# A change to a kernel

A Trainium2 kernel in raw Bass. Each change is traced through the code before it is run; then its result is given, and at the end why.

## The inputs

From the reference program:

~~~python
D_MODEL = 1024
BATCH = 1
SEQ = 512
DEPTH = 2
GLA_HEADS = 4
GLA_DK = 64
GLA_DV = 128
GLA_RANK = 16
GLA_TAU = 16.0
GLA_CHUNK = 64
DIFF_HEADS = 4
DIFF_DH = 64
DIFF_DV = 2 * DIFF_DH
Q_BLOCK = 128
A_QK = GLA_HEADS * GLA_DK
A_V = GLA_HEADS * GLA_DV
B_QK = DIFF_HEADS * 2 * DIFF_DH
B_V = DIFF_HEADS * DIFF_DV
EVEN_IN = 2 * A_QK + 2 * A_V + GLA_RANK + 2 * B_QK + B_V
EVEN_MIX = A_V + B_V
DIL_PATTERNS = ((128, 1), (512, 4), (2048, 16))
DIL_GROUPS = 3
DIL_HEADS = 4
DIL_DH = 128
ODD_IN = DIL_GROUPS * 3 * DIL_HEADS * DIL_DH
ODD_MIX = DIL_HEADS * DIL_DH
D_FF = 2816
CONV_W = 3
EPS = 1e-6
N_EVEN = (DEPTH + 1) // 2
N_ODD = DEPTH // 2
GRID_W = 64
CTX_LEN = 256
HEAD_DIM = 64
ATTN_WIDTH = D_MODEL // 2
N_Q_HEADS = ATTN_WIDTH // HEAD_DIM
N_KV_HEADS = 2
Q_GROUP = N_Q_HEADS // N_KV_HEADS
KV_WIDTH = N_KV_HEADS * HEAD_DIM
ATTN_SCALE = HEAD_DIM ** -0.5
ROPE_THETA = 10000.0
POOL_WINDOWS = (2, 4, 8, 16)
POOL_WIDTH = D_MODEL - ATTN_WIDTH
CHUNK = 128
N_MOD = 9
def setup_inputs(seed=0):
    out = dict(first_inputs(seed))
    for name, value in second_inputs(seed + 1).items():
        if name != "x":
            out[name + "_2"] = value
    return out
def setup_inputs(seed=0):
    import zlib
    import numpy as np
    out = dict(_drawn_inputs(seed))
    spreads = {}
    factors = {'norm_ffn': 2.999,
     'ev_b_a': 2.961,
     'ev_gla_gain': 6.311,
     'ev_dq_gain': 4.566,
     'ev_dk_gain': 4.969,
     'ev_lq1': 6.184,
     'ev_lk1': 8.0,
     'ev_diff_gain': 4.793,
     'od_q_gain': 8.0,
     'od_k_gain': 8.0,
     'ffn_conv_b': 6.192,
     'ctx_2': 8.0,
     'c_ctx_2': 4.253,
     'b_mod_2': 5.589,
     'norm_g_2': 3.245,
     'qk_norm_g_2': 8.0,
     'pool_scale_2': 8.0,
     'v_norm_g_2': 21.575,
     'b_sp_2': 31.081,
     'ev_lq2': 8.0,
     'ev_lk2': 8.0}
    for name, (base, spread) in spreads.items():
        noise = np.random.default_rng([zlib.crc32(name.encode()), seed]).standard_normal(out[name].shape)
        drawn = base * np.exp(spread * noise) if base else spread * noise
        out[name] = __import__('jax').numpy.asarray(drawn.astype(out[name].dtype))
    for name, factor in factors.items():
        out[name] = (out[name] * factor).astype(out[name].dtype)
    return out
~~~

## The kernel

This version passes the check below. Parts that the changes do not touch are left out, as marked.

~~~python
from contextlib import ExitStack
import numpy as np
import concourse.bass as bass
from concourse import mybir
F32 = mybir.dt.float32
F32R = mybir.dt.float32r
U32 = mybir.dt.uint32
ALU = mybir.AluOpType
ACT = mybir.ActivationFunctionType
AX_X = mybir.AxisListType.X
P = 128
D = 1024
DC = D // P
S = 512
TT = S // P
CTX = 256
FF = 2816
FC = FF // P
# ... lines 19 to 22 left out
N_MOD = 9
DIL = (1, 4, 16)
POOL_WINDOWS = (2, 4, 8, 16)
PLAN = {}
# ... lines 27 to 45 left out
SPLIT = {}
_n = 0
for _name, _k in [("mix0", 8), ("even", 8), ("cffn0", 8), ("conv0", FC), ("mix1", 8), ("odd", 4), ("cffn1", 8),
                  ("conv1", FC), ("ctx0", 8), ("ctx_ffn", FC), ("ctx1", 8), ("m00", 8), ("ffn00", FC), ("m01", 8),
                  ("a", 8), ("m02", 8), ("ffn01", FC), ("m10", 8), ("ffn10", FC), ("m11", 8), ("c", 8), ("m12", 8),
                  ("ffn11", FC)]:
    SPLIT[_name] = (_n, _k)
    _n += _k
PC = {}
_n = 0
# ... lines 56 to 62 stand in the diff
KC_IDENT, KC_M1024, KC_M128, KC_M64, KC_CAUSAL, KC_ONES = 0, 128, 256, 384, 512, 640
NKEEP = 768
KE_GLA, KE_SCAN, NEVEN = 0, 128, 640
# ... lines 66 to 68 left out
SM_MAX, SM_SUM = 8, 12
LN_EXP_SET = 6
LAMBDA_INIT = 0.2
SILU_CH = {n: FC * i for i, n in enumerate(["conv0", "conv1", "ctx_ffn", "ffn00", "ffn01", "ffn10", "ffn11"])}
CONV_CH = {"conv0": 0, "conv1": FC}
# ... lines 74 to 80 stand in the diff
        def sb(name, shape, dt=F32):
            return es.enter_context(nc.sbuf_tensor(name, shape, dt))
        def sem(name):
            return es.enter_context(nc.semaphore(name))
        x = sb("x", [P, DC, S])
        h_hi = sb("h_hi", [P, DC, S], F32R)
        h_lo = sb("h_lo", [P, DC, S], F32R)
        raw = sb("raw", [P, 2, SLAB])
        whi = sb("whi", [P, 2, SLAB], F32R)
        wlo = sb("wlo", [P, 2, SLAB], F32R)
        stg = sb("stg", [P, 2, S])
        sq = sb("sq", [P, 2, S])
        rstd = sb("rstd", [P, 2, S])
        par = sb("par", [P, NPAR])
        kp = sb("kp", [P, NKEEP])
        modT = sb("modT", [P, 144, 2])
        modA = sb("modA", [P, 8, 8])
        gates = sb("gates", [P, 7, 8])
        kctx = sb("kctx", [P, CTX])
        vctx = sb("vctx", [P, 2, P])
# ... lines 101 to 107 stand in the diff
        mean_of = {D: kp[:, KC_M1024:KC_M1024 + P], 128: kp[:, KC_M128:KC_M128 + P], 64: kp[:, KC_M64:KC_M64 + P]}
        def scope(tensors):
            made = []
            with ExitStack() as own:
# ... lines 112 to 121 stand in the diff
            ("aq", [P, 2, S]), ("ak", [P, 2, S]), ("sag", [P, 4, S]), ("bq", [P, 4, S]), ("bk", [P, 4, S]),
            ("av", [P, TT, S]), ("bv", [P, TT, S]), ("arT", [16, S]), ("wa2", [16, 256]), ("ke", [P, NEVEN]),
            ("gt", [P, 4, S]), ("decay", [P, 2, 8]), ("attm", [P, 2, S]), ("gb", [P, 2, S]), ("kk", [P, 2, S]),
            ("kkT", [P, 2, S]), ("gst", [P, 2, 7, P])])
        _, *dtmp = scope([("below", [P, 24 * S + S + 256 + NEVEN + 4 * S + 16 + 2 * S]),
                          ("dP", [P, 2, 2 * S]), ("dW", [P, 2, S]), ("dWT", [P, 2, S])])
        oq, okk, ov, ko, ko_r, oP, oW, oWT, oo = scope([
# ... lines 129 to 137 left out
        pairs = [es.enter_context(nc.psum_tensor(f"banks{i}", [P, 2, 512], F32)) for i in range(4)]
        flat = [p_[:].rearrange("p b n -> p (b n)") for p_ in pairs]
        bank = [pairs[i // 2][:, i % 2, :] for i in range(8)]
        acc = [[bank[0], bank[1]], [bank[2], bank[3]]]
        aux = bank[4:8]
        raw_loaded = [sem("raw_loaded0"), sem("raw_loaded1")]
        whi_done = sem("whi_done")
        wlo_done = sem("wlo_done")
        wlo_pool_done = sem("wlo_pool_done")
        slab_done = sem("slab_done")
        stg_ready = sem("stg_ready")
        hi_done = sem("hi_done")
        lo_done = sem("lo_done")
        x_written = sem("x_written")
        x_loaded = sem("x_loaded")
        par_loaded = sem("par_loaded")
        stage_loaded = sem("stage_loaded")
        sq_ready = sem("sq_ready")
        stat_done = sem("stat_done")
        rstd_ready = sem("rstd_ready")
        dve_step = sem("dve_step")
        act_step = sem("act_step")
        pool_step = sem("pool_step")
        tap_done = sem("tap_done")
        center_done = sem("center_done")
# ... lines 163 to 173 stand in the diff
        def att_sems(n):
            return {k: sem(f"{n}_{k}") for k in ("scores", "negmax", "probs", "weights", "turned", "copied", "mixed",
                                                 "taken")}
        def hn_sems(n):
            return {k: sem(f"{n}_{k}") for k in ("sq", "stat", "rstd", "out")}
# ... lines 179 to 185 left out
        gla = {k: sem(f"gla_{k}") for k in ("la", "abs", "b", "eb", "kk", "turned", "copied", "kv", "state", "att",
                                            "masked", "out", "taken", "lastdiff")}
        lam_sem = {k: sem(f"lam_{k}") for k in ("prod", "sum", "exp")}
        rope = {k: sem(f"rope_{k}") for k in ("rot", "done")}
        poolm = {k: sem(f"poolm_{k}") for k in ("diff", "mixed")}
        cmix = {k: sem(f"cmix_{k}") for k in ("ss", "rs", "v", "mixed", "sv")}
# ... lines 192 to 202 left out
        def projections_taken(e, name):
            end = PLAN[name][0] + PLAN[name][1]
            e.wait_ge(whi_done, end + 2)
            e.wait_ge(wlo_done, end + 2)
        block = es.enter_context(nc.Block())
        @block.sync
        def _(sp):
            sp.dma_start(x[:], xT.rearrange("(c p) t -> p c t", p=P)).then_inc(x_loaded, 16)
            for s in range(2):
                sp.dma_start(raw[:, s, :], stream[s]).then_inc(raw_loaded[s], 16)
            def load(s, slot, at):
                sp.wait_ge(wlo_done, s - 1)
                sp.wait_ge(wlo_pool_done, s - 1)
                sp.dma_start(raw[:, slot, :], at).then_inc(raw_loaded[slot], 16)
# ... lines 217 to 225 left out
            sp.wait_ge(stg_ready, SPLIT["conv1"][0] + FC)
            sp.dma_start(cx[:], ctxT.rearrange("(c p) t -> p c t", p=P)).then_inc(ctx_loaded, 16)
# ... lines 228 to 232 left out
        def _(pe):
            mm = nc.tensor.matmul
# ... lines 235 to 240 left out
            def slab_out(s, slot, a_hi, a_lo, K, T, js=(0, 1), split0=None):
                slab_split(s)
                for kc in range(K):
                    if split0 is not None:
                        pe.wait_ge(hi_done, split0 + kc + 1)
                        pe.wait_ge(lo_done, split0 + kc + 1)
                    for j in js:
                        o = acc[slot][j][:, 0:T]
                        hi, lo = w_tile(whi, slot, kc, j), w_tile(wlo, slot, kc, j)
                        mm(o, hi, a_hi[:, kc, 0:T], start=(kc == 0), stop=False)
                        mm(o, hi, a_lo[:, kc, 0:T], start=False, stop=False)
                        last = mm(o, lo, a_hi[:, kc, 0:T], start=False, stop=(kc == K - 1))
                last.then_inc(slab_done, 1)
# ... lines 254 to 265 left out
            def slabs(s0, n, a_hi, a_lo, K, T, split0=None):
                peel = min(2, n) if split0 is not None else 0
                for i in range(peel):
                    slab_out(s0 + i, (s0 + i) % 2, a_hi, a_lo, K, T, split0=split0 if i == 0 else None)
                if (n - peel) // 2 > 1:
                    with pe.Fori(0, (n - peel) // 2) as i:
                        for j in range(2):
                            s = s0 + peel + j
                            slab_out(s + 2 * i, s % 2, a_hi, a_lo, K, T)
                    rest = s0 + peel + (n - peel) // 2 * 2
                else:
                    rest = s0 + peel
                for s in range(rest, s0 + n):
                    slab_out(s, s % 2, a_hi, a_lo, K, T)
            def stat(norm, c, T):
                n = 8 * NORM[norm] + c
                pe.wait_ge(sq_ready, n + 1)
                mm(aux[0][:, 0:T], mean_of[D], sq[:, n % 2, 0:T], start=(c == 0), stop=(c == 7)).then_inc(stat_done, 1)
            def slabs_and_stats(s0, a_hi, a_lo, K, T, norm, split0=None):
                for i in range(4):
                    slab_out(s0 + i, (s0 + i) % 2, a_hi, a_lo, K, T, split0=split0 if i == 0 else None)
# ... lines 287 to 289 left out
                        stat(norm, 2 * i - 2, TOKENS[norm])
                        stat(norm, 2 * i - 1, TOKENS[norm])
# ... lines 292 to 340 stand in the diff
                    pe.wait_ge(hn["sq"], n + 1)
                    mm(aux[n % 2][:, 0:T], mean_of[width], sq[:, n % 2, 0:T], start=True, stop=True)\
                        .then_inc(hn["stat"], 1)
            def attention(sems, n0, end, scores, nblocks, w_ap, mix):
# ... lines 345 to 438 left out
            mm(aux[2][:, 0:2], ones, small[:, 0:2], start=True, stop=True).then_inc(lam_sem["sum"], 1)
# ... lines 440 to 494 left out
            split0 = SPLIT["ctx1"][0]
            slab_split(s)
            slot = s % 2
            for kc in range(DC):
                pe.wait_ge(hi_done, split0 + kc + 1)
                pe.wait_ge(lo_done, split0 + kc + 1)
# ... lines 501 to 533 left out
            def rotate(i):
# ... lines 535 to 537 left out
                src = qa[:, i, :] if i < 4 else kall[:, CTX:]
                mm(aux[2 + i % 2][:], ka[:, KA_ROT:KA_ROT + P], src, start=True, stop=True).then_inc(rope["rot"], 1)
# ... lines 540 to 572 left out
            pe.wait_ge(stg_ready, SPLIT["a"][0] + 8)
# ... lines 574 to 594 left out
        def _(act):
            step = [0]
            def link(ins):
                step[0] += 1
                ins.then_inc(act_step, 1)
                act.wait_ge(act_step, step[0])
            A = nc.scalar.activation
            def split_next(s, i2=0):
                if s + 2 < NSLAB:
                    act.wait_ge(raw_loaded[s % 2], 16 * ((s + 2) // 2 + 1) + 8 * i2)
                    act.wait_ge(slab_done, s + 1 + i2)
                    A(whi[:, s % 2, :], raw[:, s % 2, :], ACT.Copy).then_inc(whi_done, 1)
            def square(norm, c, T):
# ... lines 608 to 611 left out
                A(sq[:, n % 2, 0:T], res[T][:, c, :], ACT.Square).then_inc(sq_ready, 1)
# ... lines 613 to 625 left out
            def inverse(name, T):
# ... lines 627 to 632 left out
                inv_rms(aux[0][:, 0:T], r, r).then_inc(rstd_ready, 1)
            hn_count = [0]
            def split_hi(n, dst, T=S):
                act.wait_ge(stg_ready, n + 1)
                A(dst, stg[:, n % 2, 0:T], ACT.Copy).then_inc(hi_done, 1)
            def head_square(n, src, T=S):
                if n >= 2:
                    act.wait_ge(hn["stat"], n - 1)
                A(sq[:, n % 2, 0:T], src, ACT.Square).then_inc(hn["sq"], 1)
            def head_inverse(n, T=S):
# ... lines 643 to 646 left out
                inv_rms(aux[n % 2][:, 0:T], r, r).then_inc(hn["rstd"], 1)
# ... lines 648 to 658 left out
            def head_norm(name, srcs, ready):
                n0 = HN[name][0]
                cnt = len(srcs)
                for i in range(cnt + 1):
                    if i < cnt:
                        ready(i)
                        head_square(n0 + i, srcs[i])
                    if i:
# ... lines 667 to 678 stand in the diff
                    b = n % 2
                    g, v = acc[slot][0][:, 0:T], acc[slot][1][:, 0:T]
                    mods = name in MOD and c >= MOD[name][0]
                    if mods:
                        cm, m0, per, q0 = MOD[name]
                        m, q = m0 + per * (c - cm), q0 + 2 * (c - cm)
                    act.wait_ge(slab_done, s + 1 + i2)
                    if kind == "conv":
                        wc = PC["conv_w"] + layer * 3 * 2 * FC
                        bc = PC["conv_b"] + layer * 2 * FC
                        act.wait_ge(stg_ready, n - 1 + i2)
                        A(cg[:, b, 0:T], g, ACT.Identity, scale=par[:, bass.ds(wc + 2 * 2 * FC + c + i2, 1)],
                          bias=par[:, bass.ds(bc + c + i2, 1)]).then_inc(center_done, 1)
                        A(cv[:, b, 0:T], v, ACT.Identity, scale=par[:, bass.ds(wc + 2 * 2 * FC + FC + c + i2, 1)],
                          bias=par[:, bass.ds(bc + FC + c + i2, 1)]).then_inc(center_done, 1)
                    else:
                        act.wait_ge(stg_ready, n - 1 + i2)
                        A(sg[:, b, 0:T], g, ACT.Silu).then_inc(silu_done, 1)
# ... lines 697 to 699 left out
                    if kind == "conv":
                        act.wait_ge(tap_done, 4 * (CONV_CH[name] + c) + 2 + 4 * i2)
                        A(sg[:, b, 0:T], cg[:, b, 0:T], ACT.Silu).then_inc(silu_done, 1)
                    act.wait_ge(stg_ready, n + 1 + i2)
                    A(dst, stg[:, b, 0:T], ACT.Copy).then_inc(hi_done, 1)
# ... lines 705 to 735 left out
            def attention(sems, n0, end, width, ncomp, scale, p_ap, wt_ap):
                def expo(n):
# ... lines 738 to 741 left out
                    for c in range(ncomp):
                        w = width(n)
                        last = A(p_ap[:, b, c * S:c * S + w], flat[b][:, c * S:c * S + w], ACT.Exp, scale=scale,
                                 bias=small[:, SM_MAX + 2 * b + c:SM_MAX + 2 * b + c + 1],
                                 accum_out=small[:, SM_SUM + 4 * b + c:SM_SUM + 4 * b + c + 1])
                    last.then_inc(sems["probs"], 1)
                def copy(n):
# ... lines 749 to 752 left out
                    A(wt_ap[:, n % 2, 0:w], flat[2][:, 0:w], ACT.Copy).then_inc(sems["copied"], 1)
                expo(n0)
                for n in range(n0, end):
                    if n + 1 < end:
                        expo(n + 1)
                    copy(n)
            def take(name, i, dst, w=S):
                s = slab_of(name, i)
                act.wait_ge(slab_done, s + 1)
                if dst is not None:
                    A(dst, acc[s % 2][0][0:dst.shape[0], 0:w], ACT.Copy)
# ... lines 764 to 773 stand in the diff
                act.wait_ge(raw_loaded[b], 16)
                A(whi[:, b, :], raw[:, b, :], ACT.Copy).then_inc(whi_done, 1)
# ... lines 776 to 779 left out
            for i in range(2):
                s = slab_of("even_in", 3 + i)
                act.wait_ge(slab_done, s + 1)
# ... lines 783 to 788 stand in the diff
                take("even_in", 5 + i, qk[:, j, :])
                head_step("qk", 2 * i, slab_of("even_in", 5 + i), [qk[:, j, :], qk[:, j + 1, :]])
            ba = PC["b_a"]
            def gla_pair(p):
# ... lines 793 to 795 left out
                link(A(gt[:, 0, :], aux[2 + p][:], ACT.Abs, bias=par[:, ba + p:ba + p + 1]))
                link(A(gt[:, 1, :], gt[:, 0, :], ACT.Exp, scale=-1.0))
                A(kk[:, p, :], gt[:, 1, :], ACT.Ln, bias=ones[:, 0:1]).then_inc(gla["abs"], 1)
# ... lines 799 to 804 left out
                A(gt[:, 3, :], gt[:, 2, :], ACT.Exp, scale=1.0 / 16).then_inc(gla["lastdiff"], 1)
# ... lines 806 to 817 left out
            for p in range(2):
                act.wait_ge(gla["turned"], p + 1)
                A(kkT[:, p, :], aux[2 + p][:], ACT.Copy).then_inc(gla["copied"], 1)
            head_norm("gla", [gt[:, j, :] for j in range(4)], ready=lambda i: act.wait_ge(gla["taken"], i + 1))
            for j in range(4):
                split_hi(SPLIT["even"][0] + j, h_hi[:, j, :])
            act.wait_ge(lam_sem["sum"], 1)
            A(small[:, 2:4], aux[2][:, 0:2], ACT.Exp).then_inc(lam_sem["exp"], 1)
            attention(sem_diff, 0, 16, lambda n: (DIFF_U[n][1] + 1) * P, 2, 0.125, dtmp[0], dtmp[2])
            head_norm("diff", [bq[:, j, :] for j in range(4)], ready=lambda i: act.wait_ge(sem_diff["taken"], i + 1))
# ... lines 828 to 834 stand in the diff
            act.wait_ge(slab_done, slab_of("odd_in0"))
            act.dma_start(ko[:], k_odd).then_inc(stage_loaded, 16)
# ... lines 837 to 866 left out
            act.dma_start(ka[:], k_a).then_inc(stage_loaded, 16)
            act.dma_start(wpool[:], pool_w.rearrange("g p n -> p g n")).then_inc(stage_loaded, 16)
# ... lines 869 to 890 left out
            act.dma_start(wsp[:], w_spT.rearrange("g q p -> q g p")).then_inc(stage_loaded, 16)
            act.dma_start(bsp[:], b_sp).then_inc(stage_loaded, 16)
# ... lines 893 to 912 left out
            A(vss[:, 8:12], vss[:, 4:8], ACT.Exp, scale=-0.5).then_inc(cmix["rs"], 1)
            act.wait_ge(cmix["rs"], 1)
            for t in range(2):
                A(vt[:, t, :], vt[:, t, :], ACT.Copy, scale=vss[:, 8 + t:9 + t]).then_inc(cmix["v"], 1)
# ... lines 917 to 922 left out
        def _(dve):
            V = nc.vector
            step = [0]
            def link(ins):
                step[0] += 1
                ins.then_inc(dve_step, 1)
                dve.wait_ge(dve_step, step[0])
            WD = SLAB - WPOOL
            def split_next(s, i2=0):
                if s + 2 < NSLAB:
                    dve.wait_ge(whi_done, s + 3 + i2)
                    dve.wait_ge(slab_done, s + 1 + i2)
# ... lines 935 to 940 left out
            def norm(name, T, scale_col, shift=None, chunks=range(8)):
                dve.wait_ge(rstd_ready, NORM[name] + 1)
                n0 = SPLIT[name][0]
                for c in chunks:
# ... lines 945 to 948 left out
                    ins = V.scalar_tensor_tensor(out=y, in0=res[T][:, c, :], scalar=scale_col(c), in1=rstd[:, RSTD_SLOT[name], 0:T],
# ... lines 950 to 955 left out
            def residual(s, r, T, gate):
                i = s[1]
                dve.wait_ge(slab_done, s[0] + i + 1)
                for j in range(2):
# ... lines 960 to 963 left out
                    if gate is None:
                        ins = V.tensor_tensor(y[:, c, :], ps, y[:, c, :], ALU.add)
                    else:
                        ins = V.scalar_tensor_tensor(out=y[:, c, :], in0=ps, scalar=gates[:, gate, c:c + 1],
# ... lines 968 to 987 stand in the diff
                    V.scalar_tensor_tensor(out=modA[:, n, :], in0=modT[:, k:k + 8, w], scalar=1.0, in1=g, op0=ALU.add,
                                           op1=ALU.mult).then_inc(small_ready, 1)
                for n, ly, j, w in halves:
                    k = 72 * ly + 8 * (3 * j + 2)
                    V.tensor_scalar(gates[:, n, :], modT[:, k:k + 8, w], 1.0 if j == 1 else 0.5, None, ALU.mult)\
                        .then_inc(small_ready, 1)
                adapted[0] += len(norms) + len(halves)
                dve.wait_ge(small_ready, 1 + adapted[0])
            def ffn(name, kind, T, layer, gate, early=None):
# ... lines 997 to 1008 stand in the diff
                        k0 = CONV_CH[name] + c
                        for h, (buf, ps) in enumerate(((cg, g), (cv, v))):
                            dve.wait_ge(center_done, 2 * k0 + h + 1 + 2 * i2)
                            for tap, sh in ((1, 1), (0, 2)):
                                if sh == 2:
                                    dve.wait_ge(tap_done, 4 * k0 + 2 * h + 1 + 4 * i2)
                                V.scalar_tensor_tensor(
                                    out=buf[:, b, sh:T], in0=ps[:, 0:T - sh],
                                    scalar=par[:, bass.ds(wc + tap * 2 * FC + h * FC + c + i2, 1)],
                                    in1=buf[:, b, sh:T], op0=ALU.mult, op1=ALU.add).then_inc(tap_done, 1)
                        split_next(s, i2)
                        dve.wait_ge(tap_done, 4 * k0 + 4 + 4 * i2)
                        right = cv[:, b, 0:T]
                    else:
                        right = v[:, 0:T]
                    dve.wait_ge(silu_done, SILU_CH[name] + c + 1 + i2)
                    dve.wait_ge(hi_done, n - 1 + i2)
                    dve.wait_ge(lo_done, n - 1 + i2)
# ... lines 1027 to 1037 stand in the diff
                    with dve.Fori(0, cnt // 2 - 1) as i:
                        for j in range(2):
                            chunk(s + 2 + j, (s + j) % 2, c0 + 2 + j, 2 * i, n0 + c0 + 2 + j)
                def round_(s, r, a=0, b=4):
                    for i in range(a, b):
                        residual((s, i), r, T, gate)
                r = ROUND[name, 0]
                up(s0, 0, 8)
# ... lines 1046 to 1060 stand in the diff
            def head_out(name, i, src, gain, dst, T=S):
                n = HN[name][0] + i
                dve.wait_ge(hn["rstd"], n + 1)
                V.scalar_tensor_tensor(out=dst, in0=src, scalar=gain, in1=rstd[:, n % 2, 0:T], op0=ALU.mult,
                                       op1=ALU.mult).then_inc(hn["out"], 1)
            def head_norm(name, srcs, gain):
                for i, src in enumerate(srcs):
                    head_out(name, i, src, gain, src)
            def attention(sems, n0, end, ncomp, scale, p_ap, w_ap, nblocks, after):
                def negmax(n):
# ... lines 1071 to 1081 left out
                    V.tensor_scalar(small[:, SM_MAX + 2 * b:SM_MAX + 2 * b + ncomp], small[:, 40:40 + ncomp], -scale, None,
                                    ALU.mult).then_inc(sems["negmax"], 1)
# ... lines 1084 to 1146 left out
            def gla_pair(p):
# ... lines 1148 to 1157 left out
                V.tensor_tensor(gt[:, 2, :].rearrange("p (n c) -> p n c", c=64),
                                g3[:, :, 63:64].to_broadcast([P, 8, 64]), g3, ALU.subtract).then_inc(gla["b"], 1)
                dve.wait_ge(gla["lastdiff"], p + 1)
                V.tensor_tensor(kk[:, p, :], ak[:, p, :], gt[:, 3, :], ALU.mult).then_inc(gla["kk"], 1)
                V.scalar_tensor_tensor(out=aq[:, p, :], in0=aq[:, p, :], scalar=0.125, in1=gt[:, 0, :],
                                       op0=ALU.mult, op1=ALU.mult).then_inc(gla["eb"], 1)
                V.tensor_tensor(ak[:, p, :], ak[:, p, :], gt[:, 1, :], ALU.mult).then_inc(gla["eb"], 1)
# ... lines 1165 to 1179 left out
            for n in range(7):
# ... lines 1181 to 1183 left out
                for hd in range(4):
# ... lines 1185 to 1188 left out
                    else:
                        ins = V.scalar_tensor_tensor(out=gst[b:b + 64, p, n, :], in0=gst[b:b + 64, p, n - 1, :],
# ... lines 1191 to 1194 left out
            for hd in range(4):
# ... lines 1196 to 1202 left out
                if hd >= 1:
                    dve.wait_ge(gla["out"], hd)
                    V.tensor_copy(gt[:, hd - 1, :], aux[2 + (hd - 1) % 2][:]).then_inc(gla["taken"], 1)
            dve.wait_ge(gla["out"], 4)
            V.tensor_copy(gt[:, 3, :], aux[3][:]).then_inc(gla["taken"], 1)
# ... lines 1208 to 1212 left out
            for j in range(4):
                stg_free(n0 + j)
                V.tensor_tensor(stg[:, (n0 + j) % 2, :], gt[:, j, :], sag[:, j, :], ALU.mult).then_inc(stg_ready, 1)
# ... lines 1216 to 1218 left out
            def diff_after(n):
                hd, t = DIFF_U[n]
                if t == TT - 1:
                    dve.wait_ge(sem_diff["mixed"], n + 1)
                    V.tensor_copy(bq[:, hd, :], aux[2 + hd % 2][:]).then_inc(sem_diff["taken"], 1)
# ... lines 1224 to 1239 left out
            for ps in range(2):
# ... lines 1241 to 1262 left out
                def odd_after(n):
                    hh, r = ODD_U[n % 8]
                    if r == 3:
                        dve.wait_ge(sem_odd["mixed"], n + 1)
                        V.tensor_copy(oo[:, n // 4, :].rearrange("p (n r) -> p r n", r=4),
                                      aux[2 + hh][:].rearrange("p (r n) -> p r n", r=4)).then_inc(sem_odd["taken"], 1)
                attention(sem_odd, 8 * ps, 8 * ps + 8, 1, 128.0 ** -0.5, oP, oW, lambda n: 6, odd_after)
            dve.wait_ge(sem_odd["taken"], 4)
            n0 = SPLIT["odd"][0]
            for j in range(4):
                stg_free(n0 + j)
                V.tensor_copy(stg[:, (n0 + j) % 2, :], oo[:, j, :]).then_inc(stg_ready, 1)
            for i in range(4):
# ... lines 1276 to 1282 stand in the diff
            ffn("ctx_ffn", "swiglu", CTX, 0, 0)
            norm("ctx1", CTX, lambda c: modA[:, 1, c:c + 1], (24, 1))
            norm("m00", S, lambda c: modA[:, 2, c:c + 1], (0, 0), chunks=range(2))
            take("ctx_kv", 0, vctx[:].rearrange("p t n -> p (t n)"), w=CTX)
# ... lines 1287 to 1293 stand in the diff
            V.memset(pp[:, :, 8 + S:16 + S], 0.0)
            V.tensor_copy(vall[:, 0:2, :], vctx[:])
            def a_out(i):
                t_ = qa[:, i, :] if i < 4 else kall[:, CTX:]
                g = qn if i < 4 else qn + 1
                head_out("a", i, t_, par[:, g:g + 1], t_)
            def rotary(i):
                t_ = qa[:, i, :] if i < 4 else kall[:, CTX:]
# ... lines 1302 to 1306 left out
                V.tensor_tensor(t_, rot[:, 0, :], rot[:, 1, :], ALU.add).then_inc(rope["done"], 1)
# ... lines 1308 to 1325 left out
            def a_after(n):
                hd, t = A_U[n]
                if t == TT - 1:
                    b = 64 * (hd // 4)
                    dve.wait_ge(sem_a["mixed"], n + 1)
                    V.tensor_copy(qa[b:b + 64, hd % 4, :], aux[2 + hd % 2][b:b + 64, :]).then_inc(sem_a["taken"], 1)
# ... lines 1332 to 1337 left out
            for g in range(4):
                dve.wait_ge(poolm["mixed"], g + 1)
                stg_free(n0 + 4 + g)
                pc = PC["pool_scale"] + g
                V.tensor_scalar(stg[:, (n0 + 4 + g) % 2, :], acc[g // 2][g % 2][:], par[:, pc:pc + 1], None,
                                ALU.mult).then_inc(stg_ready, 1)
            for i in range(4):
# ... lines 1345 to 1354 stand in the diff
                dve.wait_ge(whi_done, s + 3)
                split_next(s)
            dve.wait_ge(stage_loaded, 112)
            dve.wait_ge(cmix["rs"], 1)
            for t in range(2, TT):
                V.tensor_scalar(vt[:, t, :], vt[:, t, :], vss[:, 8 + t:9 + t], None, ALU.mult).then_inc(cmix["v"], 1)
            vn = PC["v_norm"]
            n0 = SPLIT["c"][0]
            for g in range(8):
                dve.wait_ge(cmix["mixed"], g + 1)
                src = aux[2 + g % 2][:].rearrange("p (t n) -> p t n", n=P)
# ... lines 1366 to 1371 left out
                V.tensor_tensor(stg[:, (n0 + g) % 2, :], sv[:, g % 2, :], u[:, g, :], ALU.mult).then_inc(stg_ready, 1)
# ... lines 1373 to 1377 left out
        def _(pool):
            G = nc.gpsimd
            WD = SLAB - WPOOL
            step = [0]
            def link(ins):
                step[0] += 1
                ins.then_inc(pool_step, 1)
                pool.wait_ge(pool_step, step[0])
# ... lines 1386 to 1391 left out
            def splits(s0, n):
                loop = max(0, min(n, NSLAB - 2 - s0)) // 2
                if loop > 1:
                    with pool.Fori(0, loop) as i:
                        for j in range(2):
                            split_w((s0 + j) % 2, s0 + j + 3 + 2 * i, s0 + j + 1 + 2 * i)
                else:
                    loop = 0
                for s in range(s0 + 2 * loop, s0 + n):
                    if s + 2 < NSLAB:
                        split_w(s % 2, s + 3, s + 1)
            def split_h(name, T=S, first=0, count=8):
                for c in range(first, first + count):
                    n = SPLIT[name][0] + c
# ... lines 1406 to 1435 stand in the diff
                up(s0 + 20, 16, 6, 0)
                splits(s0 + 26, 4)
                if early:
                    split_h(early, TOKENS[early])
# ... lines 1440 to 1446 stand in the diff
            split_h("even", first=4, count=4)
            splits(slab_of("even_out"), 4)
            split_h("cffn0")
            ffn("conv0", S)
            split_h("mix1")
            splits(slab_of("odd_in0"), 18)
            split_h("odd", count=4)
# ... lines 1454 to 1466 left out
            for g, win in enumerate(POOL_WINDOWS):
                src, k, bufs = pp[:, g, :], 1, [pa, pb]
                while k < win:
# ... lines 1470 to 1472 left out
                    src, k, bufs = dst, 2 * k, bufs[::-1]
# ... lines 1474 to 1476 left out
                G.tensor_tensor(pd[:, g, :], pd[:, g, :], pp[:, g, 8:8 + S], ALU.subtract).then_inc(poolm["diff"], 1)
# ... lines 1478 to 1499 left out
def ffn_slabs(up, down):
    def ups(a, b):
        return [slab(up, [(c * P, c * P + P), (FF + c * P, FF + c * P + P)]) for c in range(a, b)]
    def downs(a, b):
        return [slab(down[a * P:b * P], [(256 * i, 256 * i + 256)]) for i in range(4)]
    (a0, b0), (a1, b1), (a2, b2) = GROUPS
# ... lines 1506 to 1508 left out
def weight_stream(i):
# ... lines 1510 to 1531 left out
    s += wide(np.concatenate([woa[a:b] for a, b in pair] + [woa[512:]]), 0, 4)
    s += ffn_slabs(w13[0, 1], w2[0, 1])
    s += ffn_slabs(w13[1, 0], w2[1, 0])
    s += wide(g["w_in_c_2"][0], 0, 8) + wide(g["w_out_c_2"][0], 0, 4)
    s += ffn_slabs(w13[1, 1], w2[1, 1])
# ... lines 1537 to 1544 stand in the diff
        return np.concatenate([a.reshape(-1), a.reshape(-1)])
    parts = {
        "eps": np.full(P, EPS, np.float32), "norm_mix": g["norm_mix"], "norm_ffn": g["norm_ffn"],
        "conv_w": g["ffn_conv_w"], "conv_b": g["ffn_conv_b"], "norm_g": g["norm_g_2"], "b_mod": g["b_mod_2"],
        "b_a": g["ev_b_a"], "gla_gain": g["ev_gla_gain"], "dq_gain": both(g["ev_dq_gain"]),
        "dk_gain": both(g["ev_dk_gain"]), "diff_gain": g["ev_diff_gain"],
# ... lines 1551 to 1557 stand in the diff
        c = columns(a)
        table[:, PC[name]:PC[name] + c.shape[1]] = c
    for j, name in enumerate(["ev_lq1", "ev_lq2", "ev_lk1", "ev_lk2"]):
        table[:64, PC["lam4"] + j] = g[name].reshape(-1)
    return table
def constants():
    p = np.arange(P)
    keep = np.zeros((P, NKEEP), np.float32)
# ... lines 1566 to 1594 left out
    for g, w in enumerate(POOL_WINDOWS):
        count = np.clip(t + w // 2, 0, S) - np.clip(t - w // 2, 0, S)
        a[:, KA_CNT + g * S:KA_CNT + (g + 1) * S] = 1.0 / count
    return keep, even, odd, a
def kernel(**inputs):
    import concourse.bacc as bacc
    from concourse.bass_utils import run_bass_kernel_spmd
    g = {k: np.asarray(v) for k, v in inputs.items()}
    keep, even, odd, rotary = constants()
# ... lines 1604 to 1609 stand in the diff
        "keep": keep, "k_even": even, "k_odd": odd, "k_a": rotary,
        "w_a2": np.ascontiguousarray(g["ev_w_a2"][0]),
        "pool_w": np.ascontiguousarray(g["pool_w_2"][0]),
# ... lines 1613 to 1619 stand in the diff
    build(nc, out=out, **aps)
    r = run_bass_kernel_spmd(nc, [arrays], core_ids=[0])
    return np.ascontiguousarray(r.results[0]["out"].T)[None]
~~~

## The check

Each version is built for the chip and then run in the instruction-level simulator with its race detector on. The run must end, and the outputs must be finite and agree with the reference within bounds. A version can fail by a data race, a semaphore race, a deadlock, NaN or inf, wrong values, a read of memory that it has not written, or a refusal by the build. The simulator fills memory that was never written with NaN and refuses most reads of bytes that still belong to an earlier tile.

## Change 1, to the kernel above

~~~diff
--- before.py
+++ after.py
@@ -56,7 +56,7 @@
 for _name, _k in [("eps", 1), ("norm_mix", 16), ("norm_ffn", 16), ("conv_w", 2 * 3 * 2 * FC), ("conv_b", 2 * 2 * FC),
                   ("norm_g", 48), ("b_mod", 144), ("b_a", 2), ("gla_gain", 1), ("dq_gain", 1), ("dk_gain", 1),
                   ("diff_gain", 1), ("lam4", 4), ("odq", 1), ("odk", 1), ("qkn", 2), ("pool_scale", 4),
-                  ("v_norm", 8), ("c2", 16)]:
+                  ("v_norm", 8)]:
     PC[_name] = _n
     _n += _k
 NPAR = _n
@@ -74,7 +74,7 @@
 MOD = {"conv0": (0, 0, 1, 0), "conv1": (0, FC, 1, 2 * FC), "ffn00": (0, 2 * FC, 2, 4 * FC),
        "ffn01": (0, 4 * FC, 2, 6 * FC), "ffn10": (16, 6 * FC, 2, 8 * FC)}
 NBLOCK = 2 * N_MOD * DC
-def build(nc, stream, mod_stream, params, xT, ctxT, keep, k_even, k_odd, k_a, w_a2, pool_w, w_spT, b_sp, out):
+def build(nc, stream, mod_stream, c_rows, params, xT, ctxT, keep, k_even, k_odd, k_a, w_a2, pool_w, w_spT, b_sp, out):
     def ts(i, n):
         return bass.ts(i, n)
     with ExitStack() as es:
@@ -101,7 +101,8 @@
         ident_r = sb("ident_r", [P, P], F32R)
         causal_r = sb("causal_r", [P, P], F32R)
         small = sb("small", [P, 64])
-        csil = sb("csil", [P, 16])
+        crow = sb("crow", [P, 2, D])
+        mraw = sb("mraw", [P, 2, D])
         ident = kp[:, KC_IDENT:KC_IDENT + P]
         causal = kp[:, KC_CAUSAL:KC_CAUSAL + P]
         ones = kp[:, KC_ONES:KC_ONES + P]
@@ -112,10 +113,9 @@
                 for name, shape, *dt in tensors:
                     made.append(own.enter_context(nc.sbuf_tensor(name, shape, dt[0] if dt else F32)))
             return made
-        mid_hi, mid_lo, sg, cg, cv, mprod, msum, mraw = scope([
+        mid_hi, mid_lo, sg, cg, cv = scope([
             ("mid_hi", [P, 2, 8, S], F32R), ("mid_lo", [P, 2, 8, S], F32R), ("sg", [P, 2, S]),
-            ("cg", [P, 2, S]), ("cv", [P, 2, S]), ("mprod", [P, P, DC]), ("msum", [P, 2, P]),
-            ("mraw", [P, 2, P, DC])])
+            ("cg", [P, 2, S]), ("cv", [P, 2, S])])
         _, cx = scope([("below_cx", [P, 34 * S]), ("cx", [P, DC, CTX])])
         res = {S: x, CTX: cx}
         (aq, ak, sag, bq, bk, av, bv, arT, wa2, ke, gt, decay, attm, gb, kk, kkT, gst) = scope([
@@ -163,11 +163,9 @@
         silu_done = sem("silu_done")
         ctx_loaded = sem("ctx_loaded")
         mod_loaded = [sem("mod_loaded0"), sem("mod_loaded1")]
-        mod_prod = sem("mod_prod")
-        mod_sum = sem("mod_sum")
         mod_col = sem("mod_col")
-        mod_done = sem("mod_done")
-        csil_ready = sem("csil_ready")
+        crow_loaded = sem("crow_loaded")
+        crow_ready = sem("crow_ready")
         small_ready = sem("small_ready")
         masks_ready = sem("masks_ready")
         stored = sem("stored")
@@ -292,49 +290,17 @@
                 if norm:
                     stat(norm, 6, TOKENS[norm])
                     stat(norm, 7, TOKENS[norm])
-            def mod_turn(q, at=0):
-                pe.wait_ge(mod_sum, q + 1 + at)
-                if q >= 1:
-                    pe.wait_ge(mod_done, q - 1 + at)
-                mm(aux[2 + q % 2][:, 0:1], msum[:, q % 2, :], ones[:, 0:1], start=True, stop=True)\
-                    .then_inc(mod_col, 1)
-            def ups(name, s, c0, n, split0=None):
-                if name not in MOD or c0 < MOD[name][0]:
-                    slabs(s, n, h_hi, h_lo, DC, S if name != "ctx_ffn" else CTX, split0=split0)
-                    return
-                cm, _, _, q0 = MOD[name]
-                for j in range(2):
-                    slab_out(s + j, (s + j) % 2, h_hi, h_lo, DC, S, split0=split0 if j == 0 else None)
-                    q = q0 + 2 * (c0 + j - cm)
-                    for k in (q - 3, q - 2):
-                        if k >= q0:
-                            mod_turn(k)
-                with pe.Fori(0, n // 2 - 1) as i:
-                    for j in range(2):
-                        slab_out(s + 2 + j + 2 * i, (s + j) % 2, h_hi, h_lo, DC, S)
-                        q = q0 + 2 * (c0 + 2 + j - cm)
-                        mod_turn(q - 3, 4 * i)
-                        mod_turn(q - 2, 4 * i)
             def ffn(name, split_h, T, norm, early=None):
                 s, n0 = slab_of(name), SPLIT[name][0]
-                ups(name, s, 0, 8, split0=SPLIT[split_h][0])
-                ups(name, s + 8, 8, 8)
+                slabs(s, 8, h_hi, h_lo, DC, T, split0=SPLIT[split_h][0])
+                slabs(s + 8, 8, h_hi, h_lo, DC, T)
                 slabs(s + 16, 4, mid_hi[:, 0], mid_lo[:, 0], 8, T, split0=n0)
-                ups(name, s + 20, 16, 6)
-                slabs(s + 26, 2, mid_hi[:, 1], mid_lo[:, 1], 8, T, split0=n0 + 8)
-                if name in MOD:
-                    end = MOD[name][3] + 2 * (FC - MOD[name][0])
-                    mod_turn(end - 3)
-                    mod_turn(end - 2)
-                slabs(s + 28, 2, mid_hi[:, 1], mid_lo[:, 1], 8, T)
-                if name in MOD:
-                    mod_turn(end - 1)
+                slabs(s + 20, 6, h_hi, h_lo, DC, T)
+                slabs(s + 26, 4, mid_hi[:, 1], mid_lo[:, 1], 8, T, split0=n0 + 8)
                 if early:
                     for c in range(8):
                         stat(early, c, TOKENS[early])
                 slabs_and_stats(s + 30, mid_hi[:, 0], mid_lo[:, 0], 6, T, norm, split0=n0 + 16)
-                if name in MOD:
-                    pe.wait_ge(mod_done, end)
             def head_stats(name, tiles, width, T=S):
                 for i in tiles:
                     n = HN[name][0] + i
@@ -667,12 +633,12 @@
                         head_inverse(n0 + i - 1)
                 hn_count[0] = n0 + cnt
             def mod_load(m, used, i2, per):
-                act.wait_ge(mod_prod, used + 2 * i2)
+                act.wait_ge(mod_col, used + 2 * i2)
                 if isinstance(i2, int):
                     src = mod_stream[m]
                 else:
                     src = mod_stream[bass.ds(m + per * i2, 1), :, :].rearrange("a p n -> (a p) n")
-                act.dma_start(mraw[:, m % 2].rearrange("p n k -> p (n k)"), src).then_inc(mod_loaded[m % 2], 16)
+                act.dma_start(mraw[:, m % 2], src).then_inc(mod_loaded[m % 2], 16)
             def ffn(name, kind, T, layer, norm_name, early=None):
                 s0, n0 = slab_of(name), SPLIT[name][0]
                 def chunk(s, slot, c, i2, n, dst):
@@ -764,10 +730,10 @@
                 split_next(s)
             act.dma_start(par[:], params).then_inc(par_loaded, 16)
             act.dma_start(kp[:], keep).then_inc(par_loaded, 16)
+            act.dma_start(crow[:].rearrange("p w n -> p (w n)"), c_rows).then_inc(crow_loaded, 16)
             act.dma_start(ke[:], k_even).then_inc(stage_loaded, 16)
             act.dma_start(wa2[:], w_a2).then_inc(stage_loaded, 16)
             act.wait_ge(par_loaded, 32)
-            A(csil[:], par[:, PC["c2"]:PC["c2"] + 16], ACT.Silu).then_inc(csil_ready, 1)
             for c in range(8):
                 square("mix0", c, S)
             for b in range(2):
@@ -783,6 +749,8 @@
                 for j in range(2):
                     A(sag[:, 2 * i + j, :], acc[s % 2][j][:], ACT.Silu)
                 split_next(s)
+            act.wait_ge(crow_loaded, 16)
+            A(crow[:], crow[:], ACT.Silu).then_inc(crow_ready, 1)
             load_ln_exp()
             for i in range(4):
                 qk, j = (bq, bk)[i // 2], 2 * (i % 2)
@@ -828,7 +796,7 @@
             for j in range(4):
                 split_hi(SPLIT["even"][0] + 4 + j, h_hi[:, 4 + j, :])
             last_round(slab_of("even_out"), "cffn0", S)
-            act.dma_start(mraw[:, 0].rearrange("p n k -> p (n k)"), mod_stream[0]).then_inc(mod_loaded[0], 16)
+            act.dma_start(mraw[:, 0], mod_stream[0]).then_inc(mod_loaded[0], 16)
             norm("cffn0", S)
             ffn("conv0", "conv", S, 0, "mix1")
             norm("mix1", S)
@@ -968,20 +936,24 @@
                                                      in1=y[:, c, :], op0=ALU.mult, op1=ALU.add)
                     ins.then_inc(x_written, 1)
                 split_next(s[0] + i)
-            def mod_reduce(q, at=0):
-                dve.wait_ge(mod_prod, q + 1 + at)
-                if q >= 2:
-                    dve.wait_ge(mod_col, q - 1 + at)
-                V.tensor_reduce(msum[:, q % 2, :], mprod[:], AX_X, ALU.add).then_inc(mod_sum, 1)
-            def mod_take(name, q, i2=0):
+            def mod_column(name, q, i2=0):
                 cm, m0, per, q0 = MOD[name]
-                dve.wait_ge(mod_col, q + 1 + 2 * i2)
                 m, w = (m0 + (q - q0) // 2, q % 2) if per == 1 else (m0 + q - q0, 0)
-                V.tensor_tensor(modT[:, bass.ds(m + per * i2, 1), w], aux[2 + q % 2][:, 0:1],
-                                par[:, bass.ds(PC["b_mod"] + m + per * i2, 1)], ALU.add).then_inc(mod_done, 1)
+                dve.wait_ge(mod_loaded[m % 2], 16 * (m // 2 + 1) + 8 * per * i2)
+                if q:
+                    dve.wait_ge(mod_col, q + 2 * i2)
+                V.scalar_tensor_tensor(out=flat[3], in0=mraw[:, m % 2], scalar=1.0, in1=crow[:, w], op0=ALU.mult,
+                                       op1=ALU.mult, accum_out=modT[:, bass.ds(m + per * i2, 1), w])\
+                    .then_inc(mod_col, 1)
+            def mod_bias(name):
+                cm, m0, per, q0 = MOD[name]
+                n = per * (FC - cm)
+                dve.wait_ge(mod_col, q0 + 2 * (FC - cm))
+                b0 = PC["b_mod"] + m0
+                for w in range(2 if per == 1 else 1):
+                    link(V.tensor_tensor(modT[:, m0:m0 + n, w], modT[:, m0:m0 + n, w], par[:, b0:b0 + n], ALU.add))
             adapted = [0]
-            def adapt(after, norms, halves):
-                dve.wait_ge(mod_done, after)
+            def adapt(norms, halves):
                 for n, ly, j, w in norms:
                     k = 72 * ly + 8 * (3 * j + 1)
                     g = par[:, PC["norm_g"] + 24 * ly + 8 * j:PC["norm_g"] + 24 * ly + 8 * j + 8]
@@ -997,12 +969,6 @@
                 s0, n0 = slab_of(name), SPLIT[name][0]
                 def chunk(s, slot, c, i2, n):
                     b = n % 2
-                    mods = name in MOD and c >= MOD[name][0]
-                    if mods:
-                        q0 = MOD[name][3]
-                        q = q0 + 2 * (c - MOD[name][0])
-                        if q > q0:
-                            mod_reduce(q - 1, 2 * i2)
                     g, v = acc[slot][0], acc[slot][1]
                     if kind == "conv":
                         wc = PC["conv_w"] + layer * 3 * 2 * FC
@@ -1027,11 +993,10 @@
                     V.tensor_tensor(stg[:, b, 0:T], sg[:, b, 0:T], right, ALU.mult).then_inc(stg_ready, 1)
                     if kind != "conv":
                         split_next(s, i2)
-                    if mods:
-                        for k in (q - 3, q - 2):
-                            if k >= q0:
-                                mod_take(name, k, i2)
-                        mod_reduce(q, 2 * i2)
+                    if name in MOD and c >= MOD[name][0]:
+                        q = MOD[name][3] + 2 * (c - MOD[name][0])
+                        mod_column(name, q, i2)
+                        mod_column(name, q + 1, i2)
                 def up(s, c0, cnt):
                     for j in range(2):
                         chunk(s + j, (s + j) % 2, c0 + j, 0, n0 + c0 + j)
@@ -1046,15 +1011,9 @@
                 up(s0 + 8, 8, 8)
                 round_(s0 + 16, r)
                 up(s0 + 20, 16, 6)
-                round_(s0 + 26, r + 1, 0, 2)
+                round_(s0 + 26, r + 1)
                 if name in MOD:
-                    end = MOD[name][3] + 2 * (FC - MOD[name][0])
-                    mod_take(name, end - 3)
-                    mod_reduce(end - 1)
-                    mod_take(name, end - 2)
-                round_(s0 + 26, r + 1, 2, 4)
-                if name in MOD:
-                    mod_take(name, end - 1)
+                    mod_bias(name)
                 if early:
                     early()
                 round_(s0 + 30, r + 2)
@@ -1276,7 +1235,7 @@
                 residual((slab_of("odd_out"), i), ROUND["odd", 0], S, None)
             norm("cffn1", S, lambda c: par[:, nf + 8 + c:nf + 9 + c])
             def before_last_round():
-                adapt(MOD["ffn00"][3], [(0, 0, 0, 1), (1, 0, 1, 1), (2, 0, 0, 0), (3, 0, 1, 0)],
+                adapt([(0, 0, 0, 1), (1, 0, 1, 1), (2, 0, 0, 0), (3, 0, 1, 0)],
                       [(0, 0, 0, 1), (1, 0, 0, 0)])
                 norm("ctx0", CTX, lambda c: modA[:, 0, c:c + 1], (0, 1))
             ffn("conv1", "conv", S, 1, None, early=before_last_round)
@@ -1287,7 +1246,7 @@
             qn = PC["qkn"]
             norm("m00", S, lambda c: modA[:, 2, c:c + 1], (0, 0), chunks=range(2, 8))
             ffn("ffn00", "swiglu", S, 0, 1)
-            adapt(MOD["ffn01"][3], [(4, 0, 2, 0)], [(2, 0, 1, 0), (3, 0, 2, 0)])
+            adapt([(4, 0, 2, 0)], [(2, 0, 1, 0), (3, 0, 2, 0)])
             norm("m01", S, lambda c: modA[:, 3, c:c + 1], (24, 0))
             dve.wait_ge(slab_done, slab_of("a_in"))
             V.memset(pp[:, :, 0:8], 0.0)
@@ -1345,10 +1304,10 @@
                 residual((slab_of("a_out"), i), ROUND["a", 0], S, 2)
             norm("m02", S, lambda c: modA[:, 4, c:c + 1], (48, 0))
             ffn("ffn01", "swiglu", S, 0, 3)
-            adapt(MOD["ffn10"][3], [(5, 1, 0, 0), (6, 1, 1, 0)], [(4, 1, 0, 0), (5, 1, 1, 0)])
+            adapt([(5, 1, 0, 0), (6, 1, 1, 0)], [(4, 1, 0, 0), (5, 1, 1, 0)])
             norm("m10", S, lambda c: modA[:, 5, c:c + 1], (72, 0))
             ffn("ffn10", "swiglu", S, 0, 4)
-            adapt(MOD["ffn10"][3] + 12, [(7, 1, 2, 0)], [(6, 1, 2, 0)])
+            adapt([(7, 1, 2, 0)], [(6, 1, 2, 0)])
             norm("m11", S, lambda c: modA[:, 6, c:c + 1], (96, 0))
             for i in range(8):
                 s = slab_of("c_in", i)
@@ -1406,30 +1365,17 @@
                     pool.wait_ge(hi_done, n + 1)
                     G.tensor_tensor(h_lo[:, c, 0:T], stg[:, n % 2, 0:T], h_hi[:, c, 0:T].bitcast(F32), ALU.subtract)\
                         .then_inc(lo_done, 1)
-            def mod_product(m, w, q, per, i):
-                pool.wait_ge(mod_loaded[m % 2], 16 * (m // 2 + 1) + 16 * per * i)
-                pool.wait_ge(mod_sum, q + 4 * i)
-                G.tensor_tensor(mprod[:], mraw[:, m % 2], csil[:, 8 * w:8 * w + 8].unsqueeze(1)
-                                .to_broadcast([P, P, DC]), ALU.mult).then_inc(mod_prod, 1)
             def ffn(name, T, early=None):
                 s0, n0 = slab_of(name), SPLIT[name][0]
                 def up(s, c0, cnt, slot_mid):
-                    mods = name in MOD and c0 >= MOD[name][0]
-                    if mods:
-                        cm, m0, per, q0 = MOD[name]
                     with pool.Fori(0, cnt // 2) as i:
                         for j in range(2):
                             split_w((s + j) % 2, s + j + 3 + 2 * i, s + j + 1 + 2 * i)
-                            if mods:
-                                m, q = m0 + per * (c0 + j - cm), q0 + 2 * (c0 + j - cm)
-                                mod_product(m, 0, q, per, i)
                             pool.wait_ge(hi_done, n0 + c0 + j + 1 + 2 * i)
                             G.tensor_tensor(mid_lo[:, slot_mid, bass.ds(2 * i + j, 1), 0:T],
                                             stg[:, (n0 + c0 + j) % 2, 0:T].unsqueeze(1),
                                             mid_hi[:, slot_mid, bass.ds(2 * i + j, 1), 0:T].bitcast(F32),
                                             ALU.subtract).then_inc(lo_done, 1)
-                            if mods:
-                                mod_product(m + per - 1, 2 - per, q + 1, per, i)
                 up(s0, 0, 8, 0)
                 up(s0 + 8, 8, 8, 1)
                 splits(s0 + 16, 4)
@@ -1440,7 +1386,6 @@
                 splits(s0 + 30, 4)
             for b in range(2):
                 split_w(b, b + 1, None)
-            pool.wait_ge(csil_ready, 1)
             split_h("mix0")
             splits(slab_of("even_in"), 13)
             split_h("even", count=4)
@@ -1537,8 +1482,8 @@
     assert len(s) == NSLAB
     return np.stack(s)
 def modulation_stream(w_mod):
-    w = np.asarray(w_mod).reshape(2, DC, P, N_MOD * DC, P).transpose(0, 3, 2, 4, 1)
-    return np.ascontiguousarray(w).reshape(NBLOCK, P, P * DC)
+    w = np.asarray(w_mod).reshape(2, D, N_MOD * DC, P).transpose(0, 2, 3, 1)
+    return np.ascontiguousarray(w).reshape(NBLOCK, P, D)
 def parameter_table(i):
     g = {k: np.asarray(v) for k, v in i.items()}
     def both(a):
@@ -1551,7 +1496,6 @@
         "odq": g["od_q_gain"], "odk": g["od_k_gain"],
         "qkn": np.concatenate([both(g["qk_norm_g_2"][0, 0]), both(g["qk_norm_g_2"][0, 1])]),
         "pool_scale": g["pool_scale_2"], "v_norm": g["v_norm_g_2"],
-        "c2": np.concatenate([g["c_2"].reshape(-1), g["c_ctx_2"].reshape(-1)]),
     }
     table = np.zeros((P, NPAR), np.float32)
     for name, a in parts.items():
@@ -1604,6 +1548,8 @@
     arrays = {
         "stream": weight_stream(g),
         "mod_stream": modulation_stream(g["w_mod_2"]),
+        "c_rows": np.ascontiguousarray(np.broadcast_to(
+            np.concatenate([g["c_2"].reshape(-1), g["c_ctx_2"].reshape(-1)])[None], (P, 2 * D))),
         "params": parameter_table(g),
         "xT": np.ascontiguousarray(g["x"][0].T),
         "ctxT": np.ascontiguousarray(g["ctx_2"][0].T),
@@ -1613,7 +1559,7 @@
         "w_spT": np.ascontiguousarray(g["w_sp_2"][0].transpose(0, 2, 1)),
         "b_sp": np.ascontiguousarray(np.broadcast_to(g["b_sp_2"][0][None], (P, 8, P))),
     }
-    nc = bacc.Bacc("TRN2", target_bir_lowering=False, num_devices=1)
+    nc = bacc.Bacc("TRN2", target_bir_lowering=False, num_devices=1, dynamic_dma_scratch_size=4096)
     aps = {n: nc.dram_tensor(n, a.shape, mybir.dt.from_np(a.dtype), kind="ExternalInput").ap()
            for n, a in arrays.items()}
     out = nc.dram_tensor("out", (D, S), F32, kind="ExternalOutput").ap()
~~~

### Trace

1. The hunks in order.
- Parameter table: `c2` leaves, 16 columns fewer.
- `build`: new argument `c_rows`.
- SBUF: `csil` goes; persistent `crow` [P,2,1024] and `mraw` [P,2,1024] arrive; `mprod`, `msum` and the old `mraw` leave the overlay.
- Semaphores: `mod_prod`, `mod_sum`, `mod_done`, `csil_ready` go; `crow_loaded`, `crow_ready` arrive.
- PE: `mod_turn` and `ups` go; plain `slabs`.
- ACT: `mod_load` waits `mod_col`; `crow` is loaded and passed through Silu; first block load reshaped.
- DVE: `mod_column` writes `flat[3]` (banks 6, 7) and a `modT` column; `mod_bias` adds the bias; `adapt` loses its wait.
- Pool: products and the `csil_ready` wait go.
- Host: `modulation_stream` layout, `c_rows`, scratch size 4096.

2. Does SBUF fit? `x`, `h_hi`, `h_lo` take 49152 bytes. With K=8 and two 128-column halves, SLAB is taken as 2048, so `raw`, `whi`, `wlo` take 49152. `stg`, `sq`, `rstd` take 12288. NPAR is 1+16+16+264+88+48+144+2+1+1+1+1+4+1+1+2+4+8 = 603, or 2412 bytes. `kp` is 3072, `modT` 1152, `modA` 256, `gates` 224, `kctx` and `vctx` 2048, the two masks 1024, `small` 256, `crow` and `mraw` 16384. The sum is 137420.
The GLA overlay is 49152+2048+1024+2560+8192+64+16384+7168 = 86592, giving 224012. The mid overlay is 77824; the dtmp overlay is 67136+16384 = 83520. The Trainium skill's SBUF page gives 224 KiB per partition less the descriptor scratch: 229376−4096 = 225280. The printed scopes fit with about 1,100 bytes left. The odd, a and c scopes are left out. The old total, 121164+91136 = 212300 against about 208 KiB, agrees with this accounting.

3. Does the smaller scratch starve a DMA? The scratch is the ring area for DMAs issued from Pool. Every printed DMA is on `sp` or `act`, and Pool's printed code issues none, so nothing printed draws on those rings.

4. Layout. `reshape(2, D, N_MOD*DC, P).transpose(0, 2, 3, 1)` gives [layer, block, output p, input d]. `mraw[:, m%2]` is therefore [128,1024] with partition = output and free = input. `crow[:, w]` is [128,1024], the same row on every partition, `c_2` for w=0 and `c_ctx_2` for w=1. The row dot product is the column wanted, and input order d matches without chunking.

5. Operands of `mod_column`: two SBUF fp32 tensors, both starting at partition 0, so the different-quadrant hang does not arise. The output is fp32 in PSUM, 1024 elements over banks 6 and 7, written by VectorE, which may write 4-byte types there. The shapes are all [P,1024]; `accum_out` is [P,1]. Whether `accum_out` sums rather than multiplies under `op1=mult` is not stated by the Trainium skill; an additive accumulator is the reading taken, and this stays a residual doubt.

6. Indices by hand. conv0: c=0 gives q=0,1, m=0, w=0,1. The loop's first body, c=2, gives q=4, m=2, slot 0, wait `mod_loaded[0]` ≥ 16*2 = 32. The trip i=1 has i2=2: m=4, wait 32+8*1*2 = 48 = 16*(4//2+1). The `mod_col` wait is 4+4 = 8, as q=8 needs. The last chunk, c=21, has m=21, q=42,43.
ffn00 (per 2): c=2 gives q=92, m=48, wait 16*25 = 400; with i2=2 the block is 52 and the wait 400+32 = 432 = 16*27. ffn10: c=16..21, q=176..187, m=132..143. Each count closes.

7. Who orders the Silu of `crow` before the reads? No printed line waits on `crow_ready`. Is that a race? ACT issues `A(crow[:], crow[:], ACT.Silu)` before `load_ln_exp()` and all of GLA. After it, `link` makes ACT wait on `act_step` for later ACT instructions, and ACT's queue is strict FIFO. The first `mod_column` follows `dve.wait_ge(silu_done, ...)` of conv0 chunk 0, incremented by an ACT instruction far behind the Silu. The read is covered by that later ACT increment. The DMA into `crow` is covered by `act.wait_ge(crow_loaded, 16)`.

8. Can `mod_load` deadlock, now that `mod_col` comes late in the DVE chunk? The calls stand in left-out lines. In conv, block m+1 needs block m−1 consumed, which is `mod_col` ≥ q, produced by the previous chunk's end; that chunk's `silu_done` has already been issued by ACT. In swiglu, a load of m+2 needs `mod_col` ≥ q+1, produced after `stg_ready`. The printed Silu of `sg` precedes the hidden lines, so `silu_done` does not hold it. DVE also runs `split_next(s, i2)` first, needing `whi_done`. The printed lines do not place ACT's `split_next` in the chunk. In conv it must come before the `stg_ready` wait, since DVE's `split_next` precedes `stg_ready`. No cycle follows from the printed order.

9. `mraw` reuse: a reload of the slot waits `mod_col`, incremented by the reader of that slot, and that reader waited for the slot's previous full load. Two loads of one slot are thus not in flight on one semaphore. The prefetch across stages now lies outside every overlay.

10. Banks 6 and 7. Successive writes are serialised by `dve.wait_ge(mod_col, q + 2*i2)`; q=0 has no such wait, but earlier use of `aux[2]`/`aux[3]` ended in DVE copies guarded by `mixed`, and those copies are covered by DVE's own wait on `tap_done` in the chunk. PE during ffn writes `acc` and `aux[0]` (bank 4) only; `mod_turn` was its use of 6 and 7. PE's next writes there, `rotate`, the attention mixes and the `cmix` matmuls, take operands that descend from DVE `norm` outputs issued after `mod_bias`, which waited for `mod_col` 44, 88, 132, 176, 188. That takes over from the removed `pe.wait_ge(mod_done, end)`. `flat[3]`'s contents are never used, and PE's own writes there (`rot`) use `start=True`.

11. `mod_bias`: conv0 adds columns 0..21 for w=0,1; conv1 22..43; ffn00 44..87, ffn01 88..131 and ffn10 132..143 for w=0. Each add goes through `link`, so `adapt` and the shift reads see it complete. Conv1's `early` reads at most column 39, after `mod_bias`. After ffn00 the highest read is 71; after ffn01, 119; after ffn10, 143. No bias is missed or doubled.

12. PE path: `slabs(s, 8, ..., split0)` peels two and loops three times; `slabs(s+26, 4, ..., split0)` peels two and runs two plainly. Slab order and slot parity are kept. T now comes as the argument for `ctx_ffn`; its call is left out.

13. Weighing: no fault is established. The riskiest access is DVE's read of `crow` without a wait on `crow_ready`; `dve.wait_ge(silu_done, SILU_CH[name] + c + 1 + i2)`, behind ACT's own linked chain, closes it. The remaining doubts are the tight SBUF total with hidden scopes and the accumulator's operation. The forecast is a pass.

Verdict before the run: it passes the check (chance of passing: 80 in 100).

### Result

The version passed the check. It also gave the right result on a Trainium2 chip.

## Why change 1 passed

A near version failed with a data race:

~~~text
RaceCondition: Single-core race (core 0)
WRITE(banks3) without proper synchronization with prior op WRITE(banks3) which is DVE instruction #253, but this WRITE is only synchronized with DVE instructions through #250.
[cut]
~~~

From that version to this one:

~~~diff
--- before.py
+++ after.py
@@ -103,4 +103,5 @@
         small = sb("small", [P, 64])
         crow = sb("crow", [P, 2, D])
+        mraw = sb("mraw", [P, 2, D])
         ident = kp[:, KC_IDENT:KC_IDENT + P]
         causal = kp[:, KC_CAUSAL:KC_CAUSAL + P]
@@ -113,7 +114,7 @@
                     made.append(own.enter_context(nc.sbuf_tensor(name, shape, dt[0] if dt else F32)))
             return made
-        mid_hi, mid_lo, sg, cg, cv, mraw = scope([
+        mid_hi, mid_lo, sg, cg, cv = scope([
             ("mid_hi", [P, 2, 8, S], F32R), ("mid_lo", [P, 2, 8, S], F32R), ("sg", [P, 2, S]),
-            ("cg", [P, 2, S]), ("cv", [P, 2, S]), ("mraw", [P, 2, D])])
+            ("cg", [P, 2, S]), ("cv", [P, 2, S])])
         _, cx = scope([("below_cx", [P, 34 * S]), ("cx", [P, DC, CTX])])
         res = {S: x, CTX: cx}
@@ -940,4 +941,6 @@
                 m, w = (m0 + (q - q0) // 2, q % 2) if per == 1 else (m0 + q - q0, 0)
                 dve.wait_ge(mod_loaded[m % 2], 16 * (m // 2 + 1) + 8 * per * i2)
+                if q:
+                    dve.wait_ge(mod_col, q + 2 * i2)
                 V.scalar_tensor_tensor(out=flat[3], in0=mraw[:, m % 2], scalar=1.0, in1=crow[:, w], op0=ALU.mult,
                                        op1=ALU.mult, accum_out=modT[:, bass.ds(m + per * i2, 1), w])\
~~~

Each `mod_column` call writes all of `flat[3]`, which is `banks3`, as the throwaway product of `V.scalar_tensor_tensor(out=flat[3], ...)`. The wanted value goes to `modT` through `accum_out`. Two calls run back to back per chunk, both on DVE, so the second overwrites bytes that the first may still be writing.

Applied to two `mod_column` calls, the message means that a DVE write needs synchronization even with a prior write by the same engine. The near version's write was synchronized only through DVE #250, while the prior `WRITE(banks3)` was #253. The message does not print the second write's engine or id. The only differing line that orders writes of `flat[3]` is the added wait between successive `mod_column` calls, and with it the race is gone, so the pair is two `mod_column` products.

This version adds `if q: dve.wait_ge(mod_col, q + 2 * i2)`. Each call increments `mod_col` by 1, so column q waits until all q earlier columns are complete. In the loop `i2` is 0, 2, 4 and so on, and `2 * i2` adds the four columns of each trip. Only q=0 skips the wait; no earlier `mod_column` exists then.

The other hunks move `mraw` out of the overlay. The message names `banks3`, so its run does not show what that move prevents.

No printed line reads the product from `flat[3]`. Whether the missing wait would harm a chip is not run.

The trace in hindsight. The forecast was right. Step 10 decided it: it found that `flat[3]` is banks 6 and 7 and that `dve.wait_ge(mod_col, q + 2*i2)` serialises the writes. Step 13 ranked the `crow` read as riskiest, whereas the near run failed on the write that step 10 had closed. The totals in step 2 (137420, 86592, 224012) and the waits and blocks in steps 6 and 11 recount correctly. The result settles the doubt in step 5 about the summing accumulator and the one in step 2 about the hidden scopes fitting. Steps 8 and 9 rested on unprinted `mod_load` calls, and step 2 took SLAB as 2048.

To carry over. When a reduction discards its full-size product into one fixed PSUM buffer, check that a wait or an explicit drain shows the previous write complete before each write, even on the same engine, and that a wait's value advances with the loop.
